# Transformer block: retention, sliding-window attention, gated mixing and MLP

A Trainium2 kernel in Tile, and a series of changes to it. Each change is traced through the code, then its result is given.

The kernel runs one block over 512 tokens of width 1024. It covers RMS norm, four retention heads, eight sliding-window attention heads, a gated mix with an output projection, and an MLP, with Winograd sums cutting the number of large products. Each large operand is split into a float32r high part on ScalarE and a remainder on VectorE, and `mm3` accumulates three matmuls per product in PSUM. The stages share one pool of eight PSUM banks, a `stream` pool of four `whi` and four `wlo` slots, and SBUF pools that are opened and closed as the phases pass. Tile derives the semaphores and slot releases from the reads and writes, and `issue_after` and `high_priority` only steer the order. Generators such as `wide` are advanced with `next(steps)`, so that their matmuls fall between attention steps.

## The inputs

The reference program's inputs, by name, type and shape:

~~~text
x: float32 [1, 512, 1024]
pre_mix_norm: float32 [1, 1024]
w_in: float32 [1, 1024, 5888]
w_ret_out: float32 [1, 1024, 1024]
w_swa_out: float32 [1, 512, 1024]
w_out: float32 [1, 1024, 1024]
sinks: float32 [1, 8]
post_mix_norm: float32 [1, 1024]
pre_mlp_norm: float32 [1, 1024]
w_up: float32 [1, 1024, 4096]
w_down: float32 [1, 4096, 1024]
post_mlp_norm: float32 [1, 1024]
~~~

## The kernel

This version passes the check below. Parts that the changes do not touch are left out, as marked.

~~~python
from contextlib import ExitStack
import numpy as np
import concourse.bass as bass
import concourse.tile as tile
from concourse import mybir
from concourse.masks import make_identity
from concourse._compat import with_exitstack
F32 = mybir.dt.float32
F32R = mybir.dt.float32r
AF = mybir.ActivationFunctionType
ALU = mybir.AluOpType
PSUM = bass.MemoryType.PSUM
P = 128
D_MODEL = 1024
SEQ = 512
NT = SEQ // P
KD = D_MODEL // P
RET_HEADS = 4
RET_DK = 128
RET_DV = 256
SWA_HEADS = 8
SWA_KV = 2
SWA_DH = 64
D_FF = 4096
EPS = 1e-6
MASKED = -1.0e30
H2_AHEAD = 400
CHAIN_AHEAD = 400
SUMS_AHEAD = 0
HSUM_AHEAD = 400
WARM = 7
FACTORS_AHEAD = 100
QS_AT = 1
LEFT_AHEAD = 300
T2_DMA = 4
C_QR, C_KR, C_VR, C_GR, C_QS, C_KS, C_GATE_R = (0, 512, 1024, 2048, 3072, 3584, 3840)
def log_gammas():
    return np.log(1.0 - np.exp2(-5.0 - np.arange(RET_HEADS, dtype=np.float64)))
def decay_table():
    pos = np.arange(P)
    t = np.where(
        pos[None, :] >= pos[:, None],
        np.exp(-log_gammas()[:, None, None] * (pos[:, None] + 1)), 0.0,
    )
    return np.ascontiguousarray((t * RET_DK**-0.5).transpose(1, 0, 2).astype(np.float32))
def chunk_table():
    pos, lg = np.arange(P)[:, None], log_gammas()[None, :]
    t = np.stack([np.exp(lg * (P - 1 - pos)) * RET_DK**-0.5, EPS * np.exp(-2 * lg * (pos + 1))], 1)
    return np.ascontiguousarray(t.astype(np.float32))
def distance_table():
    dist = (np.arange(P)[:, None] + P) - np.arange(2 * P)[None, :]
    return np.where((dist >= 0) & (dist < P), -dist, MASKED).astype(np.float32)
def pair_blocks(w):
    nk, npair = w.shape[0] // P, w.shape[1] // 256
    t = w.reshape(2, nk // 2, P, npair, 2, P).transpose(3, 2, 4, 0, 1, 5)
    return np.ascontiguousarray(
        np.stack([t[:, :, 1, 1], t[:, :, 1, 0], t[:, :, 0, 0], t[:, :, 0, 1]], 2)
    )
def down_blocks(w):
    t = w.reshape(4, 4, 2, P, 2, 512).transpose(2, 4, 0, 3, 1, 5)
    return np.ascontiguousarray(t)
def wide_blocks(w):
    return np.ascontiguousarray(w.reshape(2, 4, P, 2, 512).transpose(3, 0, 2, 1, 4))
def f(ap):
    return ap.bitcast(F32)
@with_exitstack
def block_kernel(ctx, tc, x, xT, pre_mix, w_in, w_v, w_g, w_gate, w_ret, w_swa, w_out, sinks, post_mix,
# ... lines 68 to 71 left out
    const = ctx.enter_context(tc.tile_pool(name="const", bufs=1))
    stream = ctx.enter_context(tc.tile_pool(name="stream", bufs=4))
    psum = ctx.enter_context(tc.tile_pool(name="psum", bufs=8, space=PSUM))
    small = ctx.enter_context(tc.tile_pool(name="small", bufs=4))
    def bank(shape, name="ps"):
        return psum.tile(shape, F32, tag="ps", name=name)
    ident = const.tile([P, P], F32, name="ident")
    make_identity(nc, ident)
    mhalf = const.tile([P, 4], F32, name="mhalf")
    nc.vector.memset(mhalf, -0.5)
    def rstd_of(sumsq, n, scale):
        ms = small.tile([P, 4], F32, name="ms")
        r = small.tile([P, 4], F32, name="rstd")
        nc.vector.tensor_scalar(ms[:, :n], sumsq, scale, EPS, op0=ALU.mult, op1=ALU.add)
        nc.gpsimd.tensor_tensor(r[:, :n], ms[:, :n], mhalf[:, :n], op=ALU.pow)
        return r
    last = {}
    def split(hi, lo, src):
        last["hi"] = nc.scalar.copy(hi, src)
        last["split"] = nc.vector.tensor_tensor(lo, src, f(hi), op=ALU.subtract)
    def raw_tile(shape):
        return stream.tile(shape, F32, name="raw", tag="raw", bufs=2)
    def parts(src, shape):
        hi = stream.tile(shape, F32R, name="whi", tag="whi")
        lo = stream.tile(shape, F32R, name="wlo", tag="wlo")
        split(hi, lo, src)
        return hi, lo
    def load_feature_pair(w, c0):
        nk = w.shape[0] // P
        raw = raw_tile([P, nk, 256])
        nc.sync.dma_start(raw, w[:, c0 : c0 + 256].rearrange("(k p) c -> p k c", p=P))
        return [parts(raw[:, :, b * P : (b + 1) * P], [P, nk, P]) for b in range(2)]
    def load_feature_blocks(w, cols):
        nk = w.shape[0] // P
        raw = raw_tile([P, 2, nk, P])
        for b, c0 in enumerate(cols):
            nc.sync.dma_start(raw[:, b], w[:, c0 : c0 + P].rearrange("(k p) c -> p k c", p=P))
        return [parts(raw[:, b], [P, nk, P]) for b in range(len(cols))]
    def load_moving(w, r0, nr, c0, width):
        raw = raw_tile([P, nr, width])
        nc.sync.dma_start(
            raw, w[r0 * P : (r0 + nr) * P, c0 : c0 + width].rearrange("(k p) c -> p k c", p=P)
        )
        return moving_parts(raw)
    def moving_parts(raw):
        nr, width = raw.shape[1], raw.shape[2]
        h = nr // 2
        tiles = [parts(raw[:, i * h : (i + 1) * h, :], [P, h, width]) for i in range(2)]
        return [(tiles[k // h][0][:, k % h, :], tiles[k // h][1][:, k % h, :]) for k in range(nr)]
    def mm3(ps, a, b, first, last, more=False):
        (ah, al), (bh, bl) = a, b
        nc.tensor.matmul(ps, ah, bh, start=first, stop=False, skip_group_check=more)
        nc.tensor.matmul(ps, ah, bl, start=False, stop=False, skip_group_check=more)
        nc.tensor.matmul(ps, al, bh, start=False, stop=last, skip_group_check=more)
    def wino_pool(stack, side="left"):
        return stack.enter_context(tc.tile_pool(name="wx", bufs=1, side=side))
# ... lines 128 to 140 left out
    def wino_sums(pool, w, bufs=2):
        rs = pool.tile([P, 2, 4, P], F32, name="rs", bufs=bufs)
        nc.sync.dma_start(rs, w[:, 1:3])
        nc.gpsimd.dma_start(rs, w[:, 0:2], accum_op=ALU.add)
        return rs
    def wino_load(w):
        raw = raw_tile([P, 3, 4, P])
        nc.sync.dma_start(raw[:, 0:2], w[:, 2:4])
        nc.sync.dma_start(raw[:, 2], w[:, 0])
        return raw
    def wino_weights(wx, rs, raw, px=None):
        a11, a12, a22 = raw[:, 0], raw[:, 1], raw[:, 2]
        def two(t, i, j):
            return {i: tuple(a[:, 0] for a in t), j: tuple(a[:, 1] for a in t)}
# ... lines 155 to 160 left out
        p24 = [(px or wx).tile([P, 2, 4, P], F32R, name=f"p24{i}") for i in range(2)]
# ... lines 162 to 164 left out
        with tc.issue_after(last["hi"].ins):
            p22 = [wx.tile([P, 4, P], F32R, name=f"p22{i}") for i in range(2)]
# ... lines 167 to 169 left out
    def wino_first(steps):
        return list(steps)[-1]
    later = []
    def wino_pair(wx, a, b, out, then=None):
        chain = bank([P, 256], "wino")
        p25 = bank([P, 2, 256], "wino")
        p3 = bank([P, 256], "wino")
        def product(ps, x, y, first=True):
            for k in range(4):
                mm3(
                    ps, tuple(o[:, k] for o in a[x]), tuple(o[:, k] for o in b[y]),
                    first and k == 0, k == 3, not first,
                )
# ... lines 183 to 196 left out
        with tc.issue_after(last["chain2"].ins):
            nc.vector.tensor_tensor(out[:, 1], p3, out[:, 1], op=ALU.add)
            if steps:
                next(steps)
        product(chain, "s3", "t3", False)
        product(p25[:, 1], "s1", "t1")
        with tc.issue_after(nc.scalar.copy(out[:, 3], chain).ins):
            if steps:
                next(steps)
        product(chain, "22", "t4", False)
        nc.vector.tensor_tensor(
            out[:, 1:4:2], out[:, 1:4:2], p25[:, 1:2].to_broadcast([P, 2, 256]), op=ALU.add
        )
        if steps:
            next(steps)
        return nxt, chain
    accpool = ctx.enter_context(tc.tile_pool(name="accpool", bufs=1))
    hctx = ExitStack()
    hpool = hctx.enter_context(tc.tile_pool(name="hpool", bufs=1))
    hT = [hpool.tile([P, KD, SEQ], F32R, name=f"hT{i}") for i in range(2)]
    hsum = [hpool.tile([P, 4, 4, 256], F32R, name=f"hsum{i}") for i in range(2)]
    bctx = ExitStack()
    kvpool = bctx.enter_context(tc.tile_pool(name="kvpool", bufs=1))
    kv = kvpool.tile([P, NT, 256], F32, name="kv")
    uctx0 = ExitStack()
    xTpool = uctx0.enter_context(tc.tile_pool(name="xTpool", bufs=1, side="right"))
    xTs = xTpool.tile([P, KD, SEQ], F32, name="xTs")
    gT = xTpool.tile([P, KD], F32, name="gT")
    xgpool = uctx0.enter_context(tc.tile_pool(name="xgpool", bufs=1, side="right"))
    xg = [xgpool.tile([P, KD, SEQ], F32R, name=f"xg{i}") for i in range(2)]
    xctx = ExitStack()
    xpool = xctx.enter_context(tc.tile_pool(name="xpool", bufs=1))
    ones = xpool.tile([P, P], F32, name="ones")
    wkv = [xpool.tile([P, KD, 256], F32R, name=f"wkv{i}") for i in range(2)]
# ... lines 231 to 239 left out
    xts = [xpool.tile([P, D_MODEL], F32, name="xt", bufs=NT) for _ in range(NT)]
# ... lines 241 to 243 left out
    for _ in range(WARM):
        nc.tensor.matmul(warm, ident, ident, start=True, stop=True)
    def split_scaled(hi, lo, src, scale):
        nc.scalar.mul(hi, src, scale)
        nc.vector.scalar_tensor_tensor(lo, src, scale, f(hi), op0=ALU.mult, op1=ALU.subtract)
    def xcol(k, t):
        return tuple(a[:, k, t * P : (t + 1) * P] for a in xg)
    kv_ps = [bank([P, 256], "ptok") for _ in range(NT)]
    for k in range(KD):
        split(wkv[0][:, k], wkv[1][:, k], raw_kv[:, k])
        split_scaled(xg[0][:, k], xg[1][:, k], xTs[:, k], gT[:, k : k + 1])
        for t in range(NT):
            mm3(kv_ps[t], xcol(k, t), tuple(a[:, k] for a in wkv), k == 0, k == KD - 1)
    rstd = [None] * NT
    diag = [None] * NT
    def token_factors(t):
        ss = small.tile([P, 2], F32, name="ss")
        junk = xpool.tile([P, D_MODEL], F32, name="junk")
        nc.scalar.activation(junk, xts[t], AF.Square, accum_out=ss[:, 0:1])
        rstd[t] = rstd_of(ss[:, 0:1], 1, 1.0 / D_MODEL)[:, 0:1]
        diag[t] = xpool.tile([P, P], F32, name="diag", bufs=NT)
        nc.vector.tensor_scalar(diag[t], ident, rstd[t], None, op0=ALU.mult)
    def norm_input(k):
        nc.vector.scalar_tensor_tensor(
            xTs[:, k], xTs[:, k], gT[:, k : k + 1], R, op0=ALU.mult, op1=ALU.mult
        )
        split(hT[0][:, k], hT[1][:, k], xTs[:, k])
    def quad(a, i, j):
        return a[:, 4 * i : 4 * i + 4, 256 * j : 256 * j + 256]
    def project_block(w, src=hT):
        ps = bank([P, SEQ], "pblk")
        for k in range(KD):
            mm3(
                ps, (w[0][:, k, :], w[1][:, k, :]), tuple(a[:, k, :] for a in src),
                k == 0, k == KD - 1,
            )
        return ps
    def factor_rows():
        R_ps = bank([P, SEQ], "R")
        for t in range(NT):
            nc.tensor.matmul(R_ps[:, t * P : (t + 1) * P], ones, diag[t], start=True, stop=True)
        R = xgpool.tile([P, SEQ], F32, name="R")
        nc.scalar.copy(R, R_ps)
        return R
    wq = [parts(raw_q[:, :, b * P : (b + 1) * P], [P, KD, P]) for b in range(2)]
    for t in range(NT):
        token_factors(t)
    qs_ps = [project_block(w, xg) for w in wq]
    with tc.high_priority(offset=FACTORS_AHEAD):
        R = factor_rows()
    for t in range(NT):
        nc.scalar.mul(kv[:, t, :], kv_ps[t], rstd[t])
    xctx.close()
    dpool = bctx.enter_context(tc.tile_pool(name="dpool", bufs=2))
    asmall = bctx.enter_context(tc.tile_pool(name="asmall", bufs=3))
    dist_sb = dpool.tile([P, 2 * P], F32, name="dist_sb", bufs=1)
    nc.sync.dma_start(dist_sb, dist)
    sink_sb = asmall.tile([P, SWA_HEADS], F32, name="sink_sb", bufs=1)
    nc.sync.dma_start(sink_sb, sinks.to_broadcast([P, SWA_HEADS]))
    def swa_queries(ps, first=False):
        qs = dpool.tile([P, SEQ], F32, name="qs", bufs=4)
        if first:
            nc.vector.scalar_tensor_tensor(
                qs, ps, SWA_DH**-0.5, R, op0=ALU.mult, op1=ALU.mult
            )
        else:
            nc.scalar.mul(qs, ps, SWA_DH**-0.5)
        return qs
    def swa_scores(b, qs):
        bias = dpool.tile([P, 2, 2 * P], F32, name="bias", bufs=1)
        m = asmall.tile([P, 2, NT], F32, name="m")
        den = asmall.tile([P, 2, NT], F32, name="den")
        sexp = asmall.tile([P, 2, NT], F32, name="sexp")
        negm = asmall.tile([P, 2, NT], F32, name="negm")
        banks = [[bank([P, 2, 2 * P], "swa_s") for _ in range(2)] for _ in range(2)]
        for blk in range(NT):
            k0 = max(blk - 1, 0) * P
            k1 = (blk + 1) * P
            for g in range(2):
                rows = slice(g * SWA_DH, (g + 1) * SWA_DH)
                nc.tensor.matmul(
                    banks[blk // 2][g][:, blk % 2, : k1 - k0],
                    qs[rows, blk * P : (blk + 1) * P], ksT[rows, b // 2, k0:k1],
                    start=True, stop=True,
                )
        probs = []
        for g in range(2):
            head = 2 * b + g
            nc.vector.tensor_scalar(
                bias[:, g, :], dist_sb, float(2.0 ** (-8.0 / SWA_HEADS * (head + 1))), None,
                op0=ALU.mult,
            )
            s = dpool.tile([P, NT, 2 * P], F32, name="s", tag="s")
            for bp in range(2):
                ps = banks[bp][g]
                for i in range(2):
                    blk = 2 * bp + i
                    lo = P if blk == 0 else 0
                    nc.vector.tensor_tensor_reduce(
                        s[:, blk, lo:], ps[:, i, : 2 * P - lo], bias[:, g, lo:], 1.0,
                        sink_sb[:, head : head + 1], ALU.add, ALU.max,
                        accum_out=m[:, g, blk : blk + 1],
                    )
            nc.vector.tensor_scalar(negm[:, g, :], m[:, g, :], -1.0, None, op0=ALU.mult)
            nc.vector.tensor_scalar(
                sexp[:, g, :], m[:, g, :], -1.0, sink_sb[:, head : head + 1],
                op0=ALU.mult, op1=ALU.add,
            )
            for blk in range(NT):
                lo = P if blk == 0 else 0
                nc.scalar.activation(
                    s[:, blk, lo:], s[:, blk, lo:], AF.Exp, bias=negm[:, g, blk : blk + 1],
                    accum_out=den[:, g, blk : blk + 1],
                )
            nc.scalar.activation(sexp[:, g, :], sexp[:, g, :], AF.Exp)
            nc.vector.tensor_add(den[:, g, :], den[:, g, :], sexp[:, g, :])
            nc.vector.reciprocal(den[:, g, :], den[:, g, :])
            for blk in range(NT):
                lo = P if blk == 0 else 0
                nc.vector.tensor_scalar(
                    s[:, blk, lo:], s[:, blk, lo:], den[:, g, blk : blk + 1], None, op0=ALU.mult
                )
            probs.append(s)
        return probs
    def swa_transpose(probs):
        out = []
        for s in probs:
            psd = bank([P, NT, P], "psd")
            psp = bank([P, NT - 1, P], "psp")
            for blk in range(NT):
                nc.tensor.transpose(psd[:, blk, :], s[:, blk, P:], ident)
            for blk in range(1, NT):
                nc.tensor.transpose(psp[:, blk - 1, :], s[:, blk, :P], ident)
            pd = dpool.tile([P, NT, P], F32, name="pd")
            pp = dpool.tile([P, NT - 1, P], F32, name="pp")
            nc.scalar.copy(pd, psd)
            nc.scalar.copy(pp, psp)
            out.append((pd, pp))
        return out
    def swa_values(b, probs_t):
        pso = bank([P, SEQ], "pso")
        c0 = P + (b // 2) * SWA_DH
        o = [pso[g * SWA_DH : (g + 1) * SWA_DH] for g in range(2)]
        for blk in range(NT):
            sl = slice(blk * P, (blk + 1) * P)
            if blk:
                for g in range(2):
                    nc.tensor.matmul(
                        o[g][:, sl], kv[:, blk - 1, c0 : c0 + SWA_DH],
                        probs_t[g][1][:, blk - 1, :], start=True, stop=False,
                    )
            for g in range(2):
                nc.tensor.matmul(
                    o[g][:, sl], kv[:, blk, c0 : c0 + SWA_DH], probs_t[g][0][:, blk, :],
                    start=blk == 0, stop=True,
                )
        split(swaT[0][:, b, :], swaT[1][:, b, :], pso)
    def ret_keys(kT, h):
        ps = bank([P, NT - 1, P], "ret_k")
        for c in range(NT - 1):
            nc.tensor.transpose(ps[:, c, :], kT[:, c * P : (c + 1) * P], ident)
        kd = [rpool.tile([P, NT - 1, P], F32R, name=f"kd{i}", bufs=1) for i in range(2)]
        scale = chunk_sb[:, 0, h : h + 1]
        nc.scalar.mul(kd[0], ps, scale)
        nc.vector.scalar_tensor_tensor(
            kd[1], ps, scale, f(kd[0]), op0=ALU.mult, op1=ALU.subtract
        )
        return kd
    def ret_scores(qT, kT, h):
        ps = bank([P, NT, P], "ret_s")
        for c in range(NT):
            sl = slice(c * P, (c + 1) * P)
            nc.tensor.matmul(ps[:, c, :], kT[:, sl], qT[:, sl], start=True, stop=True)
        p = rpool.tile([P, NT, P], F32, name="pt", tag="qk")
        pt = [rpool.tile([P, NT, P], F32R, name=f"pt{i}", bufs=1) for i in range(2)]
        nc.vector.tensor_tensor(
            p, ps, decay_sb[:, h : h + 1, :].to_broadcast([P, NT, P]), op=ALU.mult
        )
        split(pt[0], pt[1], p)
        return pt
    def ret_states(kd, v, h):
        decayed = float(np.exp(log_gammas()[h] * P))
        states, prev = [], None
        for c in range(NT - 1):
            ps = bank([P, RET_DV], "ret_st")
            mm3(ps, tuple(a[:, c, :] for a in kd), tuple(a[:, c, :] for a in v), True, True)
            st = [rpool.tile([P, RET_DV], F32R, name=f"st{i}", bufs=3) for i in range(2)]
            cur = rpool.tile([P, RET_DV], F32, name="st")
            if prev is None:
                nc.scalar.copy(cur, ps)
            else:
                nc.vector.scalar_tensor_tensor(
                    cur, prev, decayed, ps, op0=ALU.mult, op1=ALU.add
                )
            split(st[0], st[1], cur)
            states.append(st)
            prev = cur
        return states
    def ret_values(q, pt, states, v, h):
        mv = rpool.tile([P, NT, 2], F32, name="mv")
        retn = retns[h // 2][:, :, (h % 2) * RET_DV : (h % 2 + 1) * RET_DV]
        pss = []
        for ip in range(2):
            ps = bank([P, 2, RET_DV], "ret_v")
            for i in range(2):
                c = 2 * ip + i
                mm3(
                    ps[:, i, :], tuple(a[:, c, :] for a in pt), tuple(a[:, c, :] for a in v),
                    True, c == 0,
                )
                if c:
                    mm3(
                        ps[:, i, :], tuple(a[:, (c - 1) * P : c * P] for a in q),
                        states[c - 1], False, True,
                    )
            for i in range(2):
                st = rpool.tile([P, nc.vector.BN_STATS_DIM], F32, name="bns")
                nc.vector.bn_stats(st, ps[:, i, :])
                nc.vector.bn_aggr(mv[:, 2 * ip + i, :], st)
            pss.append(ps)
        ms = rpool.tile([P, NT], F32, name="rms")
        r = rpool.tile([P, NT], F32, name="rr")
        nc.vector.tensor_scalar(ms, mv[:, :, 1], chunk_sb[:, 1, h : h + 1], None, op0=ALU.add)
        nc.gpsimd.tensor_tensor(r, ms, mhalf, op=ALU.pow)
        for ib in range(NT):
            nc.vector.tensor_scalar(
                retn[:, ib, :], pss[ib // 2][:, ib % 2, :], mv[:, ib, 0:1], r[:, ib : ib + 1],
                op0=ALU.subtract, op1=ALU.mult,
            )
    def wide_load(w_, i, j):
        raw = raw_tile([P, 4, 512])
        nc.sync.dma_start(raw, w_[i, j])
        return raw
    def wide_sums(pool, w_, **kw):
        both = pool.tile([P, 2, 4, 512], F32, name="acc", **kw)
        sx, sy = both[:, 0], both[:, 1]
        nc.sync.dma_start(sx, w_[1, 0])
        nc.gpsimd.dma_start(sx, w_[1, 1], accum_op=ALU.add)
        nc.sync.dma_start(sy, w_[0, 0])
        return sx, sy
    def wide(w_, sx, sy, out):
        def c(i, half, tb):
            return out[:, 2 * half + tb, i * 512 : (i + 1) * 512]
        def product(ps, w, y, first=True):
            for tb in range(2):
                for k in range(4):
                    mm3(
                        ps[tb], tuple(o[:, k, tb * P : (tb + 1) * P] for o in hB[y]), w[k],
                        first and k == 0, k == 3, not first,
                    )
        def two():
            return [bank([P, 512], "wide") for _ in range(2)]
        chain = two()
        w = moving_parts(sy)
        nc.gpsimd.dma_start(sy, w_[1, 0], accum_op=ALU.add)
        product(chain, w, "11")
        for tb in range(2):
            nc.scalar.copy(c(0, 0, tb), chain[tb])
        yield
        p5 = two()
        w = moving_parts(sx)
        nc.gpsimd.dma_start(sx, w_[0, 0], accum_op=ALU.add)
        product(p5, w, "t1")
        for tb in range(2):
            nc.scalar.copy(c(1, 1, tb), p5[tb])
        yield
        p2 = two()
        product(p2, moving_parts(wide_load(w_, 0, 1)), "21")
        for tb in range(2):
            nc.vector.tensor_tensor(c(0, 0, tb), p2[tb], c(0, 0, tb), op=ALU.add)
        yield
        w = moving_parts(sx)
        nc.gpsimd.dma_start(sx, w_[0, 1], accum_op=ALU.add)
        product(chain, w, "t2", False)
        for tb in range(2):
            nc.scalar.copy(c(0, 1, tb), chain[tb])
            nc.vector.tensor_tensor(c(0, 1, tb), c(0, 1, tb), c(1, 1, tb), op=ALU.add)
        yield
        product(chain, moving_parts(sy), "t3", False)
        for tb in range(2):
            nc.scalar.copy(c(1, 0, tb), chain[tb])
            nc.vector.scalar_tensor_tensor(
                c(1, 1, tb), c(1, 0, tb), -1.0, c(1, 1, tb), op0=ALU.mult, op1=ALU.subtract
            )
        yield
        product(chain, moving_parts(wide_load(w_, 1, 1)), "t4", False)
        for tb in range(2):
            nc.scalar.mul(c(1, 0, tb), chain[tb], -1.0)
        yield
        p3 = two()
        product(p3, moving_parts(sx), "22")
        for tb in range(2):
            nc.vector.tensor_tensor(c(0, 1, tb), p3[tb], c(0, 1, tb), op=ALU.add)
        yield
    def load_qk(h):
        return load_feature_blocks(w_in, (C_QR + h * RET_DK, C_KR + h * RET_DK))
    qs = [swa_queries(qs_ps[0], True)]
    kk2 = dpool.tile([P, SWA_KV, NT, 2, SWA_DH], F32, name="kk2", tag="s")
    ksT = dpool.tile([P, SWA_KV, SEQ], F32, name="ksT", bufs=1)
    for g in range(SWA_KV):
        for i in range(2):
            nc.gpsimd.tensor_copy(kk2[:, g, :, i, :], kv[:, :, g * SWA_DH : (g + 1) * SWA_DH])
        ps = bank([P, SEQ])
        for t in range(NT):
            nc.tensor.transpose(
                ps[:, t * P : (t + 1) * P], kk2[:, g, t].rearrange("p i d -> p (i d)"), ident
            )
        nc.scalar.copy(ksT[:, g, :], ps)
    qs.append(swa_queries(qs_ps[1], True))
    wq = load_feature_pair(w_in, C_QS + 256)
    qs.append(swa_queries(project_block(wq[0], xg), True))
    sv = wide_sums(accpool, w_v, tag="acc")
    for k in range(KD):
        norm_input(k)
    qs.append(swa_queries(project_block(wq[1])))
    wqk = load_qk(0)
    hB = wino_tokens(
        None, *(tuple(quad(a, i, j) for a in hT) for i in range(2) for j in range(2)),
        [quad(xTs, i, j) for i in range(2) for j in range(2)], hsum,
    )
    uctx0.close()
    sctx = ExitStack()
    spool = sctx.enter_context(tc.tile_pool(name="spool", bufs=1, side="right"))
    swaT = [spool.tile([P, 4, SEQ], F32R, name=f"swaT{i}") for i in range(2)]
    vpool = sctx.enter_context(tc.tile_pool(name="vpool", bufs=1, side="right"))
    rctx = ExitStack()
    rpool = rctx.enter_context(tc.tile_pool(name="rpool", bufs=2, side="right"))
    decay_sb = rpool.tile([P, RET_HEADS, P], F32, name="decay_sb", bufs=1)
    nc.sync.dma_start(decay_sb, decay)
    chunk_sb = rpool.tile([P, 2, RET_HEADS], F32, name="chunk_sb", bufs=1)
    nc.sync.dma_start(chunk_sb, chunk)
    def ret_block(w):
        t = rpool.tile([P, SEQ], F32, name="qk", tag="qk")
        nc.scalar.copy(t, project_block(w))
        return t
    def ret_query(w):
        qT = ret_block(w)
        qc = [rpool.tile([P, SEQ - P], F32R, name=f"qc{i}", bufs=1) for i in range(2)]
        split(qc[0], qc[1], qT[:, P:])
        return qT, qc
    qT, qc = ret_query(wqk[0])
    kT = ret_block(wqk[1])
    vg = vpool.tile([P, NT, D_MODEL], F32, name="vg", tag="vg")
    steps = wide(w_v, *sv, vg)
    for i in range(4):
        probs = swa_scores(i, qs[i])
        next(steps)
        if i < 3:
# ... lines 592 to 594 left out
    retn_all = accpool.tile([P, 2, NT, 512], F32, name="retn", tag="acc")
# ... lines 596 to 599 left out
    xypool = xyctx.enter_context(tc.tile_pool(name="xypool", bufs=1))
    for h in range(RET_HEADS):
# ... lines 602 to 604 left out
        else:
            vg = vpool.tile([P, NT, D_MODEL], F32, name="vg", tag="vg")
# ... lines 607 to 620 left out
        if h + 1 < RET_HEADS:
            qc = [rpool.tile([P, SEQ - P], F32R, name=f"qc{i}", bufs=1) for i in range(2)]
# ... lines 623 to 632 left out
    def ret_out(fb):
        r = retns[fb // 4]
        ps = bank([P, SEQ], "ret_t")
        for t in range(NT):
            nc.tensor.transpose(
                ps[:, t * P : (t + 1) * P], r[:, t, (fb % 4) * P : (fb % 4 + 1) * P], ident
            )
        split(retT[0][:, fb, :], retT[1][:, fb, :], ps)
    def swa_out(fb, ws):
        ps = bank([P, SEQ], "ys")
        for r in range(4):
            mm3(
                ps, tuple(a[:, r, (fb % 2) * P : (fb % 2 + 1) * P] for a in ws),
                tuple(a[:, r, :] for a in swaT), r == 0, r == 3,
            )
        return ps
    def load_swa(bp):
        raw = raw_tile([P, 4, 256])
        nc.sync.dma_start(
            raw, w_swa[:, bp * 256 : (bp + 1) * 256].rearrange("(k p) c -> p k c", p=P)
        )
        return parts(raw, [P, 4, 256])
    actx = ExitStack()
    apool = actx.enter_context(tc.tile_pool(name="apool", bufs=1, side="right"))
    retT = [apool.tile([P, KD, SEQ], F32R, name=f"retT{i}") for i in range(2)]
    ys_all = vpool.tile([P, KD, SEQ], F32, name="ys", tag="vg")
# ... lines 659 to 666 left out
    sgr = accpool.tile([P, 4, 4, 256], F32, name="sgr", tag="acc")
    sig = [None] * KD
    gates = [(name, bp) for bp in range(KD // 2) for name in "rs"]
    def gate_sums(i):
        name, bp = gates[i]
        return wino_sums(wx, w_gate[bp + (KD // 2 if name == "s" else 0)])
    rsum = [gate_sums(0)]
    def gate_weights(n):
        name, bp = gates[n]
        if len(rsum) < len(gates):
            rsum.append(gate_sums(len(rsum)))
        return wino_weights(wx, rsum[n], wino_load(w_gate[bp + (KD // 2 if name == "s" else 0)]))
    def gate(n, a, then):
        name, bp = gates[n]
        if name == "s":
            g = apool.tile([P, 4, 256], F32, name="sgs", bufs=1)
# ... lines 683 to 702 left out
    def ret_weights(bp):
        raw = raw_tile([P, KD, 256])
        nc.sync.dma_start(raw, w_ret[:, bp * 256 : (bp + 1) * 256].rearrange("(k p) c -> p k c", p=P))
        wr = []
        for b in range(2):
            wr.append(parts(raw[:, :, b * P : (b + 1) * P], [P, KD, P]))
            yield wr
        yield wr
        yield wr
# ... lines 712 to 734 left out
    wpool = wctx.enter_context(tc.tile_pool(name="wpool", bufs=1))
    mctx = ExitStack()
    mpool = mctx.enter_context(tc.tile_pool(name="mpool", bufs=16))
    fctx = ExitStack()
    wo = []
    def load_wo(n, pool):
        wo.append([pool.tile([P, KD, 512], F32R, name=f"wo{i}{n}") for i in range(2)])
# ... lines 742 to 753 left out
    for bp in range(KD // 2):
# ... lines 755 to 757 left out
        for b in range(2):
            hi = mpool.tile([P, SEQ], F32R, name="mhi", tag="m")
            lo = mpool.tile([P, SEQ], F32R, name="mlo", tag="m")
# ... lines 761 to 764 left out
    gpool = ctx.enter_context(tc.tile_pool(name="gpool", bufs=1, side="right"))
    x1 = [gpool.tile([P, D_MODEL], F32, name="x1", bufs=NT) for _ in range(NT)]
    uc = [None] * 3 + [gpool.tile([P, 4, 4, 256], F32, name="uc3")]
    tctx = ExitStack()
    tmp = tctx.enter_context(tc.tile_pool(name="tmp", bufs=3, side="right"))
    fpool = fctx.enter_context(tc.tile_pool(name="fpool", bufs=1))
    load_wo(1, fpool)
    g_post = tmp.tile([P, D_MODEL], F32, name="g_post", bufs=1)
    g_mlp = tmp.tile([P, D_MODEL], F32, name="g_mlp", bufs=1)
# ... lines 774 to 777 left out
    def square_sum(srcs, junk):
        ss = small.tile([P, 2], F32, name="ss2")
        for i, s in enumerate(srcs):
            c = slice(i * 512, (i + 1) * 512)
            nc.scalar.activation(junk[:, c], s, AF.Square, accum_out=ss[:, i : i + 1])
        nc.vector.tensor_add(ss[:, 0:1], ss[:, 0:1], ss[:, 1:2])
        return rstd_of(ss[:, 0:1], 1, 1.0 / D_MODEL)
    h2 = []
    for half in range(2):
# ... lines 787 to 797 left out
        with tc.high_priority(offset=CHAIN_AHEAD):
            for t in range(2):
                tt = 2 * half + t
                hn = tmp.tile([P, D_MODEL], F32, name="zg")
                r = square_sum(zs[t], hn)
                zg = tmp.tile([P, D_MODEL], F32, name="zg")
# ... lines 804 to 812 left out
    NH = 3
# ... lines 814 to 816 left out
    ucpool = ctx.enter_context(tc.tile_pool(name="ucpool", bufs=1))
    uc[0] = accpool.tile([P, 4, 4, 256], F32, name="uc0", tag="acc")
    uc[1] = ucpool.tile([P, 4, 4, 256], F32, name="uc1")
    uctx = ExitStack()
    h2pool = uctx.enter_context(tc.tile_pool(name="h2pool", bufs=1))
    h2spool = uctx.enter_context(tc.tile_pool(name="h2spool", bufs=1))
    h2c = [h2pool.tile([P, 2, 4, 256], F32R, name=f"h2c{i}") for i in range(2)]
    h2d = [h2spool.tile([P, 4, 256], F32R, name=f"h2d{i}") for i in range(2)]
    h2s = [h2spool.tile([P, 4, 4, 256], F32R, name=f"h2s{i}") for i in range(2)]
    rspool = uctx.enter_context(tc.tile_pool(name="rspool", bufs=1))
    px = uctx.enter_context(tc.tile_pool(name="px", bufs=1))
    wx = wino_pool(uctx)
    pctx = ExitStack()
    ppool = pctx.enter_context(tc.tile_pool(name="ppool", bufs=1))
    h2b = [ppool.tile([P, 4, 256], F32R, name=f"h2b{i}") for i in range(2)]
# ... lines 832 to 862 left out
    def load_up_pair(fp):
        raw = raw_tile([P, 4, 4, P])
        nc.sync.dma_start(raw, w_up[fp])
        return [
            parts(raw[:, q : q + 2].rearrange("p q k c -> p (q k) c"), [P, KD, P]) for q in (2, 0)
        ]
    def first_ups(half, fps):
        for fp in fps:
            if half == 0 or fp == 0:
                held[fp] = load_up_pair(fp)
            for b in range(2):
                up_half(fp, b, held[fp][b], half)
# ... lines 875 to 888 left out
    dpool2 = ctx.enter_context(tc.tile_pool(name="dpool2", bufs=1, side="right"))
    uc[2] = dpool2.tile([P, 4, 4, 256], F32, name="uc2")
    tch = [None] * 4
    def load_t(j):
        pool = dpool2 if j == 0 else dpool3
        tch[j] = pool.tile([P, 4, 512], F32, name=f"tch{j}")
        nc.sync.dma_start(tch[j], w_down[0, 0, j])
    usum = []
    def up_weights(fp):
        while len(usum) < 16 - NH and len(usum) < fp - NH + 3:
            f = len(usum) + NH
            pool, bufs = (dpool2, 1) if f % 3 == 2 else (rspool, 2)
            usum.append(wino_sums(pool, w_up[f], bufs))
        return wino_weights(wx, usum[fp - NH], wino_load(w_up[fp]), px)
# ... lines 903 to 926 left out
    dpool3 = ctx.enter_context(tc.tile_pool(name="dpool3", bufs=1))
    for j in range(1, 4):
        load_t(j)
    g_out = dpool3.tile([P, D_MODEL], F32, name="g_out")
    nc.sync.dma_start(g_out, post_mlp.to_broadcast([P, D_MODEL]))
    p1c = [dpool3.tile([P, 512], F32, name="p1c", bufs=2) for _ in range(2)]
    p15 = [dpool3.tile([P, 512], F32, name="p15", bufs=2) for _ in range(2)]
    u3 = [dpool3.tile([P, 512], F32, name="u3", bufs=2) for _ in range(2)]
    def banks2(name):
        return [bank([P, 512], name) for _ in range(2)]
    def left(j, q):
        hi, lo = (ring.tile([P, 4, 256], F32R, name=f"left{i}") for i in range(2))
        split(hi, lo, uc[j][:, q])
        return hi, lo
    def right(src):
        return [parts(src[:, 2 * i : 2 * i + 2], [P, 2, 512]) for i in range(2)]
    def product(ps, a, b, h, first, last, tb, c=slice(0, 512)):
        for i in (2 * h, 2 * h + 1):
            mm3(
                ps[tb], tuple(o[:, i, tb * P : (tb + 1) * P] for o in a),
                tuple(o[:, i % 2, c] for o in b[h]), first and i == 0, last and i == 3,
            )
    def product2(ps, j, a, b):
        for h in range(2):
            for tb in range(2):
                product(ps, a, b, h, j == 0, j == 3, tb)
    def t_add(dst, k, c, j):
        nc.gpsimd.dma_start(dst, w_down[k, c, j], accum_op=ALU.add)
    def load_b(k, c, j, alone=2):
        raw = stream2.tile([P, 4, 512], F32, name="rb") if j == alone else raw_tile([P, 4, 512])
        nc.sync.dma_start(raw, w_down[k, c, j])
        return raw
    stream2 = ctx.enter_context(tc.tile_pool(name="stream2", bufs=1))
    junks = ctx.enter_context(tc.tile_pool(name="junks", bufs=4))
    ring = ctx.enter_context(tc.tile_pool(name="ring", bufs=2))
    fin = ctx.enter_context(tc.tile_pool(name="fin", bufs=2))
    p1, p2, p5 = banks2("p1"), banks2("p2"), banks2("p5")
    def step_p1(j):
        with tc.high_priority(offset=LEFT_AHEAD if j == 0 else 0):
            with tc.issue_after(last["chain"].ins):
                a = left(j, 0)
            with tc.issue_after(last["chain2"].ins):
                b = right(tch[j])
        t_add(tch[j], 0, 1, j)
        product2(p1, j, a, b)
    def step_p2(j):
        with tc.issue_after(last["chain2"].ins), tc.high_priority(offset=LEFT_AHEAD if j == 0 else 0):
            a, b = left(j, 2), right(load_b(1, 0, j, 4))
        product2(p2, j, a, b)
    def step_p5(j):
        a, b = left(j, 1), right(tch[j])
        if j < T2_DMA:
            t_add(tch[j], 1, 1, j)
        nc.vector.tensor_tensor(uc[j][:, 1], uc[j][:, 1], uc[j][:, 0], op=ALU.add)
        nc.vector.tensor_tensor(uc[j][:, 0], uc[j][:, 3], uc[j][:, 1], op=ALU.subtract)
        product2(p5, j, a, b)
# ... lines 983 to 988 left out
    def squares(t, i, src):
        w = src.shape[1]
        junk = junks.tile([P, 512], F32, name="junk2")
        ss = fin.tile([P, 1], F32, name="ssf", bufs=9)
        nc.scalar.activation(junk[:, :w], src, AF.Square, accum_out=ss)
        ms = fin.tile([P, 1], F32, name="msf", bufs=9)
        rest = EPS if i == 0 else ms0[t][:, 0:1]
        nc.vector.tensor_scalar(ms, ss, 1.0 / D_MODEL, rest, op0=ALU.mult, op1=ALU.add)
        ms0[t] = ms
    def residual(t, r, parts_of):
        for c0, z in parts_of:
            c = slice(c0, c0 + z.shape[1])
            nc.vector.scalar_tensor_tensor(
                z, z, r[:, 0:1], x1[t][:, c], op0=ALU.mult, op1=ALU.add
            )
            nc.sync.dma_start(out[t * P : (t + 1) * P, c], z)
    def factor(t):
        r = fin.tile([P, 1], F32, name="rf", bufs=4)
        nc.gpsimd.tensor_tensor(r, ms0[t], mhalf[:, 0:1], op=ALU.pow)
        return r
    def weigh(n, src):
        nc.vector.tensor_tensor(src, src, g_out[:, n * 512 : (n + 1) * 512], op=ALU.mult)
    for tb in range(2):
        nc.scalar.copy(p1c[tb], p1[tb])
        v = fin.tile([P, 512], F32, name="c", bufs=4)
        nc.vector.tensor_tensor(v, p2[tb], p1c[tb], op=ALU.add)
        squares(tb, 0, v)
        weigh(0, v)
        outz[tb] = v
        nc.vector.tensor_tensor(p15[tb], p1c[tb], p5[tb], op=ALU.add)
    p6, p3 = banks2("p6"), banks2("p3")
    p7 = None
    rb = {}
    def step_p6(j):
        if j >= T2_DMA:
            nc.vector.tensor_tensor(tch[j], tch[j], rb[j], op=ALU.add)
        a, b = left(j, 1), right(tch[j])
        t_add(tch[j], 1, 0, j)
        nc.vector.tensor_tensor(uc[j][:, 1], uc[j][:, 2], uc[j][:, 1], op=ALU.subtract)
        product2(p6, j, a, b)
    def step_p3(j):
        a, b = left(j, 1), right(rb[j])
        t_add(rb[j], 0, 1, j)
        product2(p3, j, a, b)
    def step_p7(j):
        product2(p7, j, left(j, 0), right(rb[j]))
# ... lines 1035 to 1044 left out
    def combine(tb):
        nc.vector.tensor_tensor(p15[tb], p6[tb], p15[tb], op=ALU.subtract)
        nc.vector.tensor_tensor(u3[tb], p6[tb], p1c[tb], op=ALU.subtract)
        nc.vector.tensor_tensor(p1c[tb], p3[tb], p15[tb], op=ALU.add)
        squares(tb, 1, p1c[tb])
        nc.vector.tensor_tensor(u3[tb], p7[tb], u3[tb], op=ALU.add)
        v = fin.tile([P, 512], F32, name="c", bufs=4)
        nc.vector.tensor_tensor(v, p7[tb], p15[tb], op=ALU.add)
        squares(2 + tb, 0, v)
        outz[2 + tb] = v
    for j in range(2):
        a, b = left(j, 3), right(tch[j])
        for h in range(2):
            for tb in range(2):
                product(p4, a, b, h, j == 0, j == 1 and tb == 1, tb)
        combine(j)
    ab = [(left(j, 3), right(tch[j])) for j in (2, 3)]
    for tb in range(2):
        weigh(1, outz[2 + tb])
        weigh(1, p1c[tb])
    with tc.issue_after(last["split"].ins):
        for tb in range(2):
            residual(tb, factor(tb), ((0, outz[tb]), (512, p1c[tb])))
    for j in (2, 3):
        for h in range(2):
            product(p4, *ab[j - 2], h, False, j == 3, 0)
    nc.vector.tensor_tensor(u3[0], p4[0], u3[0], op=ALU.subtract)
    squares(2, 1, u3[0])
    weigh(0, u3[0])
    residual(2, factor(2), ((512, outz[2]), (0, u3[0])))
    nc.vector.tensor_tensor(u3[1], p4[1], u3[1], op=ALU.subtract)
    zs = []
    for i in range(2):
        c = slice(i * 256, (i + 1) * 256)
        ps = bank([P, 256], "p4c")
        for j in (2, 3):
            for h in range(2):
                product([None, ps], *ab[j - 2], h, j == 2, j == 3, 1, c)
        z = junks.tile([P, 512], F32, name="junk2")[:, :256]
        nc.vector.tensor_tensor(u3[1][:, c], ps, u3[1][:, c], op=ALU.add)
        squares(3, 1 + i, u3[1][:, c])
        nc.vector.tensor_tensor(z, u3[1][:, c], g_out[:, c], op=ALU.mult)
        zs.append((i * 256, z))
    residual(3, factor(3), [(512, outz[3])] + zs)
_INS = ['x', 'xT', 'pre_mix_norm', 'w_in', 'w_v', 'w_g', 'w_gate', 'w_ret_out', 'w_swa_out', 'w_out', 'sinks', 'post_mix_norm',
        'pre_mlp_norm', 'w_up', 'w_down', 'post_mlp_norm']
def kernel(**inputs):
    import concourse.bacc as bacc
    from concourse.bass_utils import run_bass_kernel_spmd
    nc = bacc.Bacc("TRN2", target_bir_lowering=False, num_devices=1, dynamic_dma_scratch_size=1024)
    arrays, args = {}, []
    w_in = np.asarray(inputs["w_in"])
    inputs = dict(
        inputs, w_in=w_in[:, :, :C_GATE_R],
        xT=np.asarray(inputs["x"])[0].T.reshape(KD, P, SEQ),
        pre_mix_norm=np.asarray(inputs["pre_mix_norm"]).reshape(KD, P).T,
        w_v=wide_blocks(w_in[0, :, C_VR:C_GR]),
        w_g=wide_blocks(w_in[0, :, C_GR:C_QS]),
        w_gate=pair_blocks(w_in[0, :, C_GATE_R:]),
        w_up=pair_blocks(np.asarray(inputs["w_up"])[0]),
        w_down=down_blocks(np.asarray(inputs["w_down"])[0]),
    )
    given = [(n, np.ascontiguousarray(inputs[n])) for n in _INS]
    for name, a in given + [("decay", decay_table()), ("chunk", chunk_table()), ("dist", distance_table())]:
        arrays[f"in_{name}"] = a
        args.append(
            nc.dram_tensor(f"in_{name}", a.shape, mybir.dt.from_np(a.dtype), kind="ExternalInput").ap()
        )
    args.append(nc.dram_tensor("out_0", (1, SEQ, D_MODEL), F32, kind="ExternalOutput").ap())
    with tile.TileContext(nc) as tc:
        block_kernel(tc, *args)
    r = run_bass_kernel_spmd(nc, [arrays], core_ids=[0])
    return r.results[0]["out_0"]
~~~

## The check

Each version is built for the chip and then run in the instruction-level simulator with its race detector on. The run must end, and the outputs must be finite and agree with the reference within bounds. A version can fail by a data race (a PSUM bank conflict among them), a semaphore race, a deadlock, NaN or inf, wrong values, a read of memory that it has not written, or a refusal by the build. The simulator fills memory that was never written with NaN and refuses most reads of bytes that still belong to an earlier tile. Tile gives a tile its slot at its first write; tiles of one tag take their slots in the order in which the code first writes them, while other ready work may be reordered; a deadlock over slots is found when the kernel is built.

## Change 1, to the kernel above

~~~diff
--- before.py
+++ after.py
@@ -1073,19 +1073,27 @@
     weigh(0, u3[0])
     residual(2, factor(2), ((512, outz[2]), (0, u3[0])))
     nc.vector.tensor_tensor(u3[1], p4[1], u3[1], op=ALU.subtract)
-    zs = []
+    z = junks.tile([P, 512], F32, name="junk2")
     for i in range(2):
         c = slice(i * 256, (i + 1) * 256)
         ps = bank([P, 256], "p4c")
         for j in (2, 3):
             for h in range(2):
                 product([None, ps], *ab[j - 2], h, j == 2, j == 3, 1, c)
-        z = junks.tile([P, 512], F32, name="junk2")[:, :256]
         nc.vector.tensor_tensor(u3[1][:, c], ps, u3[1][:, c], op=ALU.add)
-        squares(3, 1 + i, u3[1][:, c])
-        nc.vector.tensor_tensor(z, u3[1][:, c], g_out[:, c], op=ALU.mult)
-        zs.append((i * 256, z))
-    residual(3, factor(3), [(512, outz[3])] + zs)
+        if i == 0:
+            squares(3, 1, u3[1][:, c])
+            nc.vector.tensor_tensor(z[:, c], u3[1][:, c], g_out[:, c], op=ALU.mult)
+    junk = junks.tile([P, 512], F32, name="junk2")
+    ms = fin.tile([P, 1], F32, name="msf", bufs=9)
+    nc.vector.tensor_tensor_reduce(
+        junk[:, c], u3[1][:, c], u3[1][:, c], 1.0 / D_MODEL, ms0[3][:, 0:1], ALU.mult, ALU.add,
+        accum_out=ms,
+    )
+    r = fin.tile([P, 1], F32, name="rf", bufs=4)
+    nc.gpsimd.tensor_tensor(r, ms, mhalf[:, 0:1], op=ALU.pow)
+    nc.vector.tensor_tensor(z[:, c], u3[1][:, c], g_out[:, c], op=ALU.mult)
+    residual(3, r, ((512, outz[3]), (0, z)))
 _INS = ['x', 'xT', 'pre_mix_norm', 'w_in', 'w_v', 'w_g', 'w_gate', 'w_ret_out', 'w_swa_out', 'w_out', 'sinks', 'post_mix_norm',
         'pre_mlp_norm', 'w_up', 'w_down', 'post_mlp_norm']
 def kernel(**inputs):
~~~

The final token block now writes both halves of its columns 0 to 511 into one `z` tile, takes the second half's square sum with a `tensor_tensor_reduce` seeded from `ms0[3]`, and stores `z` in one residual step. Two things are to be checked: whether `ms` equals `ms0[3]` plus the second half's squares over `D_MODEL`, and whether `z` keeps its `junk2` slot until its residual is stored.

In `swa_scores` the same instruction takes its fifth argument as the seed of the reduction: `sink_sb` enters the max of the scores. Here each product `u3[1]·u3[1]` is scaled by `1.0 / D_MODEL` and added onto `ms0[3][:, 0:1]`. That tile holds `EPS` and the columns 512 to 1023 from `squares(3, 0, v)` in `combine(1)`, plus columns 0 to 255 from `squares(3, 1, u3[1][:, c])`. After the loop `c` is still 256 to 511, whose addition from `ps` precedes the reduction. So `ms` is the full mean square plus `EPS`, and the `pow` with `mhalf` reads two SBUF tiles on GpSimd.

Pool `junks` has four `junk2` slots. `z` takes its slot at the write of `z[:, c]` for `i == 0`, after the last `squares` junk, and only `junk` is first written after it. The older junks have no accessor beyond their Square activation, so `junk` uses one of the other three slots. The slot of `z` is released only after all its accessors, the store of columns 0 to 511 included.

Verdict: it passes the check.

Result: the version passed the check.

## Change 2, to the kernel above

~~~diff
--- before.py
+++ after.py
@@ -270,9 +270,11 @@
         split(hT[0][:, k], hT[1][:, k], xTs[:, k])
     def quad(a, i, j):
         return a[:, 4 * i : 4 * i + 4, 256 * j : 256 * j + 256]
-    def project_block(w, src=hT):
+    def project_block(w, src=hT, amid=None):
         ps = bank([P, SEQ], "pblk")
         for k in range(KD):
+            if amid and k == KD // 2:
+                amid()
             mm3(
                 ps, (w[0][:, k, :], w[1][:, k, :]), tuple(a[:, k, :] for a in src),
                 k == 0, k == KD - 1,
@@ -288,9 +290,9 @@
     wq = [parts(raw_q[:, :, b * P : (b + 1) * P], [P, KD, P]) for b in range(2)]
     for t in range(NT):
         token_factors(t)
-    qs_ps = [project_block(w, xg) for w in wq]
-    with tc.high_priority(offset=FACTORS_AHEAD):
-        R = factor_rows()
+    R = []
+    qs_ps = [project_block(wq[0], xg), project_block(wq[1], xg, lambda: R.append(factor_rows()))]
+    R = R[0]
     for t in range(NT):
         nc.scalar.mul(kv[:, t, :], kv_ps[t], rstd[t])
     xctx.close()
~~~

The `factor_rows` call moves from after both query projections, where it had raised priority, to the middle of the second one, through a callback in `project_block`. Two things are to be checked: whether `R_ps` can get a bank while `kv_ps` and both `pblk` tiles hold theirs, and whether the open accumulation in `ps` keeps its partial sum across the `R_ps` matmuls.

Pool `psum` has eight slots under the tag `ps`, one bank each. At `k == KD // 2`, which is 4, `kv_ps` holds four banks and the two `pblk` tiles hold two, so `R_ps` is the seventh. Counting `warm` as well gives eight. The inputs of `R_ps` are `ones` and the `diag` tiles of `token_factors`: `diag` has `bufs=NT`, four slots, and its chain runs from `xts` through the Square, `rstd_of` and the multiplication of `ident`. No step of that chain reads `pblk`, so TensorE waiting for `diag[t]` closes no circle.

The second `ps` has received 12 matmuls, the first with `start=True`. Then, in code order, four `R_ps` matmuls come with `start=True`, followed by 12 more into `ps` with `start=False`. The Trainium skill's PSUM page limits the clearing of written bits to the 2 KiB bank being written. `R_ps` is another bank, so the bits and sums of `ps` stand. Its own four writes cover disjoint 128-column ranges and accumulate nothing, so clearing their bits loses no data. `R = R[0]` binds the SBUF tile before `swa_queries` and `norm_input` read it.

Verdict: it passes the check.

Result: the version passed the check.

## Change 3, on top of change 1

~~~diff
--- before.py
+++ after.py
@@ -377,7 +377,7 @@
             pd = dpool.tile([P, NT, P], F32, name="pd")
             pp = dpool.tile([P, NT - 1, P], F32, name="pp")
             nc.scalar.copy(pd, psd)
-            nc.scalar.copy(pp, psp)
+            last["copy"] = nc.scalar.copy(pp, psp)
             out.append((pd, pp))
         return out
     def swa_values(b, probs_t):
@@ -496,6 +496,9 @@
         chain = two()
         w = moving_parts(sy)
         nc.gpsimd.dma_start(sy, w_[1, 0], accum_op=ALU.add)
+        ws1 = moving_parts(sx)
+        nc.gpsimd.dma_start(sx, w_[0, 0], accum_op=ALU.add)
+        yield
         product(chain, w, "11")
         for tb in range(2):
             nc.scalar.copy(c(0, 0, tb), chain[tb])
~~~

In `wide`, a split of `sx` into `ws1`, an accumulating load of `w_[0, 0]` and a `yield` are added before the first product, and `swa_transpose` records its last copy. Two things are to be checked: whether `sx` holds the intended weight sum at each later `moving_parts(sx)`, and whether the callers' `next(steps)` calls still complete `vg` before it is read.

`wide_sums` leaves `w_[1, 0] + w_[1, 1]` in `sx`. The added lines split that into `ws1`, which no product of `wide` takes, and add `w_[0, 0]` to `sx`. The second stage still runs `w = moving_parts(sx)` and its own accumulating load of `w_[0, 0]`. So `product(p5, w, "t1")` multiplies `w_[0, 0] + w_[1, 0] + w_[1, 1]`, one term too many. The splits for `"t2"` and `"22"` then hold `w_[0, 0]` twice. Tile orders every split and load on `sx`, so these sums are reproducible.

`nc.scalar.mul(c(1, 0, tb), chain[tb], -1.0)` stores `chain`, which collects `"11"`, `"t2"`, `"t3"` and `"t4"`. Neither `p5` nor `p3` enters it, so the extra `hB["t2"]` times `w_[0, 0]` stays in columns 512 to 1023 of `vg` for token blocks 0 and 1.

The new `yield` is a second risk, since any further `next(steps)` calls are in lines left out: `wide` now has eight stops instead of seven. The wrong operand is met first, at the third stop, within the four printed `next(steps)` calls. Of the stages reached afterwards all but `"21"` carry a wrong sum, and a stage not reached leaves its block of `vg` unfinished.

Verdict: it gives wrong values.

Result: the version gave wrong values.

~~~text
output 0 (1, 512, 1024): relative error 9.270e-01 (under 2e-2 is asked for); farthest at (0, 443, 56): -146.8751220703125 for 153.25814819335938
~~~
